# A change to a kernel

A Trainium2 kernel in raw Bass. Each change is traced through the code before it is run; then its result is given, and at the end why.

## The inputs

From the reference program:

~~~python
D_MODEL = 1024
BATCH = 1
SEQ = 256
DEPTH = 2
CHUNK = 64
N_MIXERS = 2
EPS = 1e-6
GDN_QK_HEADS = 8
GDN_V_HEADS = 16
GDN_HEAD_DIM = 128
GDN_QK_WIDTH = GDN_QK_HEADS * GDN_HEAD_DIM
GDN_V_WIDTH = GDN_V_HEADS * GDN_HEAD_DIM
GDN_CONV_CH = 2 * GDN_QK_WIDTH + GDN_V_WIDTH
GDN_IN_WIDTH = GDN_CONV_CH + GDN_V_WIDTH + 2 * GDN_V_HEADS
CONV_WIDTH = 4
FOX_HEADS = 16
FOX_HEAD_DIM = 64
FOX_WIDTH = FOX_HEADS * FOX_HEAD_DIM
FOX_IN_WIDTH = 4 * FOX_WIDTH + FOX_HEADS
Q_BLOCK = 128
N_LAYERS_A = (DEPTH + 1) // 2
N_LAYERS_B = DEPTH // 2
DEPTH_2 = 1
N_HEADS = 16
N_KV_HEADS = 2
GROUP = N_HEADS // N_KV_HEADS
HEAD_DIM = 64
WINDOW = 128
BLOCK = 128
ATTN_SCALE = 1.0 / math.sqrt(HEAD_DIM)
NEG_INF = -1e30
POOL_WINDOWS = (2, 4, 8, 16)
N_POOL_GROUPS = len(POOL_WINDOWS)
POOL_GROUP = 128
POOL_W = N_POOL_GROUPS * POOL_GROUP
Q_W = N_HEADS * HEAD_DIM
KV_W = N_KV_HEADS * HEAD_DIM
IN_W = Q_W + 2 * KV_W + POOL_W + 2 * D_MODEL
PEER_HEADS = 8
N_KEYS = 128
D_KEY = 256
def setup_inputs(seed=0):
    out = dict(first_inputs(seed))
    for name, value in second_inputs(seed + 1).items():
        if name != "x":
            out[name + "_2"] = value
    return out
def setup_inputs(seed=0):
    import zlib
    import numpy as np
    out = dict(_drawn_inputs(seed))
    spreads = {}
    factors = {'b_qn_w': 3.872, 'b_kn_w': 3.876, 'b_in_2': 2.671, 'attn_sinks_2': 6.22}
    for name, (base, spread) in spreads.items():
        noise = np.random.default_rng([zlib.crc32(name.encode()), seed]).standard_normal(out[name].shape)
        drawn = base * np.exp(spread * noise) if base else spread * noise
        out[name] = __import__('jax').numpy.asarray(drawn.astype(out[name].dtype))
    for name, factor in factors.items():
        out[name] = (out[name] * factor).astype(out[name].dtype)
    return out
~~~

## The kernel

This version passes the check below. Parts that the changes do not touch are left out, as marked.

~~~python
from contextlib import ExitStack
import concourse.bass as bass
from concourse import mybir
F32 = mybir.dt.float32
R32 = mybir.dt.float32r
B16 = mybir.dt.bfloat16
U32 = mybir.dt.uint32
ALU = mybir.AluOpType
ACT = mybir.ActivationFunctionType
AX_X = mybir.AxisListType.X
P = 128
D = 1024
KC = D // P
S = 256
TT = S // P
TW = 256
NEG = -1.0e30
GQ = 8
GV = 16
# ... lines 20 to 26 left out
N_ADA = 8
T_AIN = N_ADA
T_AOUT = T_AIN + 24
# ... lines 30 to 37 left out
def program(nc, x, c, norm_w, ada_w, ada_b, a_w_in, a_conv_w, a_A_log, a_dt_bias, a_norm_w, a_w_out,
# ... lines 39 to 42 left out
    with ctx:
# ... lines 44 to 47 left out
        AR = sb("arena", [P, 32768])
# ... lines 49 to 54 left out
        CONDR = sb("cond_rows", [P, KC, P])
        def at(off, n, tensor=AR):
            return tensor[:, off:off + n]
        RAW = [at(0, 2048, RAW01), at(2048, 2048, RAW01), at(28672, 2048), at(30720, 2048)]
        RAW = [r.rearrange("p (k n) -> p k n", k=KC) for r in RAW]
        X = at(0, 2048).rearrange("p (a n) -> p a n", a=TT)
        GATE = at(2048, 2048).rearrange("p (l n) -> p l n", l=2)
        BLK = at(4096, 8192).rearrange("p (b t) -> p b t", t=S)
        ZB = at(12288, 4096).rearrange("p (b t) -> p b t", t=S)
        T0 = 16384
# ... lines 65 to 72 left out
        ident = small(128)
        ones = small(128)
# ... lines 75 to 78 left out
        COLS = small(238)
        NSC = small(16).rearrange("p (l k) -> p l k", l=2)
        NSH = small(16).rearrange("p (l k) -> p l k", l=2)
        eps6 = small(1)
# ... lines 83 to 87 left out
        MC = small(16)
        MC2 = small(2)
# ... lines 90 to 101 left out
        NGT = pshare[:, 0:32].rearrange("p (c h) -> p c h", c=2)
        BT = pshare[:, 32:64].rearrange("p (c h) -> p c h", c=2)
        EGT = pshare[:, 64:80]
        NBE = pshare[:, 80:96]
# ... lines 106 to 110 left out
        ps = [ctx.enter_context(nc.psum_tensor(f"ps{b}", [P, 512], F32)) for b in range(8)]
        x_in, vec_in, rows_in, bias_in = sem("x_in"), sem("vec_in"), sem("rows_in"), sem("bias_in")
        gate_in = sem("gate_in")
        raw_in = [sem(f"raw_in{s}") for s in range(4)]
        raw_free = sem("raw_free")
# ... lines 116 to 118 left out
        ada_free = sem("ada_free")
# ... lines 120 to 123 left out
        mod_T, mod_cols, mod_diag, gate_ready = (
# ... lines 125 to 133 left out
        g_sq, g_sum, g_ln, g_rn, g_norm, g_qk, g_kk, g_k0, g_k0s, g_kks = (
# ... lines 135 to 137 left out
        h_gb, h_row, h_eg, h_dta, h_dt, h_lt, h_xt, h_xm, h_xT, h_x0, h_vs, h_vT, h_bv, h_kd = (
            sem("h_gb"), sem("h_row"), sem("h_eg"), sem("h_dta"), sem("h_dt"), sem("h_lt"), sem("h_xt"),
            sem("h_xm"), sem("h_xT"), sem("h_x0"), sem("h_vs"), sem("h_vT"), sem("h_bv"), sem("h_kd"))
        h_p, h_pm, h_d, h_xx = sem("h_p"), sem("h_pm"), sem("h_d"), sem("h_xx")
        h_at, h_qd = sem("h_at"), sem("h_qd")
        h_s3, h_c3, h_o, h_os, h_sq, h_oss, h_oln, h_orn, h_og, h_out = (
            sem("h_s3"), sem("h_c3"), sem("h_o"), sem("h_os"), sem("h_sq"), sem("h_oss"), sem("h_oln"),
            sem("h_orn"), sem("h_og"), sem("h_out"))
# ... lines 146 to 168 left out
        def raw_count(base, i, u):
            n = base + u
            quads = 48 * ((n - T_WQ) // 4 + 1) if n >= T_WQ else 0
            gates = (0, 0, 32 + 16 * GQ, 32)[n % 4] if n >= T_AOUT else 0
            return 16 * i + (16 * (n // 4 + 1) + gates + quads)
        def w_slot(base, u):
# ... lines 175 to 180 stand in the diff
            return tile_no(base, i, u) - (8 if base >= T_BIN else 0)
        def bank(base, u):
            return ps[(base - N_ADA + u) % 2]
        def conv_col(tap, b):
            return COLS[:, tap * 32 + b:tap * 32 + b + 1]
        CW, CN, CB, CP, CMX, CFF, CAN, CQN, CKN, CC = 0, 128, 144, 174, 178, 186, 194, 195, 196, 197
        CADA = 206
        VEC_ROWS = 110
        S1 = at(T0, 128)
        S2 = AR[:, T0 + 128:T0 + 256]
        vec_rows = [(norm_w.rearrange("l (k p) -> (l k) p", p=P), 16), (b_in.rearrange("a (k p) -> (a k) p", p=P), 30),
                    (pool_scale.rearrange("a (k p) -> (a k) p", p=P), 4), (ln_mix_g.rearrange("a (k p) -> (a k) p", p=P), 8),
                    (ln_ffn_g.rearrange("a (q k i) -> (a k) q i", q=4, k=KC), 8), (a_norm_w, 1)]
        def bcast(ap, n):
            return ap.unsqueeze(1).broadcast_to([P, n, ap.shape[1]])
# ... lines 196 to 202 stand in the diff
        CR = [two(at(T0 + 5120 + 512 * s_, 512)) for s_ in range(2)]
        CY = [two(at(T0 + 6144 + 512 * s_, 512)) for s_ in range(2)]
        BG = at(T0 + 10752, 512)
        TLY = AR[0:16, T0 + 9984:T0 + 10240]
# ... lines 207 to 213 stand in the diff
        for g_ in range(2):
# ... lines 215 to 229 stand in the diff
        aQ = two(at(aq + 1024, 512))
        aK, aVS = at(aq + 1536, 256), at(aq + 1792, 256)
        aVP = at(aq + 2048, 512).rearrange("p (a g n) -> p a g n", a=2, g=2)
        aNC = two(at(aq + 2560, 512))
        aPR = [at(aq + 3072 + 384 * g_, 384) for g_ in range(2)]
        aPT = [at(aq + 3840 + 384 * g_, 384) for g_ in range(2)]
# ... lines 236 to 288 left out
        def _(sp):
# ... lines 290 to 341 left out
            for u in range(4):
                if u < 2:
                    sp.wait_ge(lo_ready, T_AOUT - N_ADA - 1 + u)
                else:
                    sp.wait_ge(raw_free, 4 + N_ADA + u - 1)
                src = ada_w[0][:, 2 * D + TW * u:2 * D + TW * u + TW]
                sp.dma_start(RAW[2 + u % 2], src.rearrange("(k p) n -> p k n", p=P)).then_inc(raw_in[2 + u % 2], 16)
            with sp.Fori(0, GQ) as i:
                sp.wait_ge(raw_free, i + (8 + N_ADA))
                sp.dma_start(RAW[2], ada_w[1][:, bass.ds(TW * i, TW)].rearrange("(k p) n -> p k n", p=P)).then_inc(raw_in[2], 16)
            sp.wait_ge(raw_free, 8 + N_ADA + GQ)
            sp.wait_ge(g_qk, 2 * GQ)
            sp.wait_ge(h_vs, GV)
            for u in range(4):
                src = ada_w[1][:, 2 * D + TW * u:2 * D + TW * u + TW]
# ... lines 357 to 362 stand in the diff
                    load(T_BIN, i, u, b_w_in[0], 4 * TW * i + TW * u)
            for u in range(4):
                load(T_BOUT, 0, u, b_w_out[0], TW * u)
            sp.wait_ge(x_ready, 2)
            sp.dma_start(FNW, first_final_w.unsqueeze(0).broadcast_to([P, D])).then_inc(fn_in, 16)
            with sp.Fori(0, 3) as i:
# ... lines 369 to 480 left out
        def _(act):
# ... lines 482 to 544 left out
            def convolve(i, n):
# ... lines 546 to 549 left out
                for b in range(2):
                    act.activation(CY[n % 2][:, b, :], CR[n % 2][:, b, :], ACT.Copy,
                                   scale=COLS[:, bass.ds(8 * i + (2 * n + b + 96), 1)]).then_inc(cv_y, 1)
# ... lines 553 to 567 left out
            act.activation(EGT, NGT[:, 1, :], ACT.Exp, scale=-1.0).then_inc(tail_act, 1)
            act.wait_ge(cv_out, 16)
            def squares_a(j, g):
                act.activation(SQ[g][:, 0:256], BLK[:, bass.ds(j, 1), :], ACT.Square).then_inc(g_sq, 1)
                act.activation(SQ[g][:, 256:512], BLK[:, bass.ds(j + 8, 1), :], ACT.Square).then_inc(g_sq, 1)
            def norms_a(i, more=True):
                for g in range(2):
                    act.wait_ge(g_norm, 4 * i + (2 * g + 2))
                    act.wait_ge(g_sum, 2 * i + (g + 1))
                    act.activation(RN[g], ps[6 + g][:, :], ACT.Ln, bias=eps6).then_inc(g_ln, 1)
                    if more:
                        squares_a(2 * i + (g + 2), g)
                for g in range(2):
                    act.wait_ge(g_ln, 2 * i + (g + 3))
                    act.activation(RN[g], RN[g], ACT.Exp, scale=-0.5).then_inc(g_rn, 1)
            act.sem_inc(g_ln, 2)
            for g in range(2):
                squares_a(g, g)
# ... lines 586 to 643 stand in the diff
                for u in range(4):
                    hi(T_AOUT + 4 * kh, 0, u + 1)
            norm(1, lambda k: NSC[:, 1, k:k + 1], lambda k: NSH[:, 1, k:k + 1], eps6, 32, 3)
            with act.Fori(0, 3) as i:
                for u in range(4):
                    hi(T_BIN, i, u + 1)
                    product(T_BIN, i, u)
                    act.activation(BLK[:, bass.ds(8 * i + 2 * u, 2), :], bank(T_BIN, u)[:, :], ACT.Copy).then_inc(bank_free, 1)
            for u in range(12, 16):
                hi(T_BIN, 0, u + 1)
                product(T_BIN, 0, u)
                act.activation(BLK[:, 2 * u:2 * u + 2, :], bank(T_BIN, u)[:, :], ACT.Silu).then_inc(bank_free, 1)
# ... lines 656 to 659 left out
            act.activation(fE, fL, ACT.Exp, scale=-1.0).then_inc(b_g, 1)
# ... lines 661 to 673 left out
            def attention(i, it0, layer_b, more=True):
                if layer_b and more:
                    squares(i + 1)
                for g in range(2):
# ... lines 678 to 682 left out
                    if not layer_b:
                        act.activation(ESK[:, g, :], NM[:, g, :], ACT.Exp,
                                       bias=sink[:, bass.ds(2 * i + (2 * it0 - 16 + g), 1)]).then_inc(a_sk, 1)
# ... lines 686 to 702 left out
            def project(u0, i, u, func):
                hi(T_CIN + u0, i, u + 1, k=kof(T_CIN + u0 + u + 1) if u0 + u + 1 == 15 else KC)
                product(T_CIN + u0, i, u)
                for b in range(2):
                    blk = 8 * i + (2 * (u0 + u) + b)
                    ins = act.activation(BLK[:, bass.ds(blk, 1), :], bank(T_CIN + u0, u)[:, b * S:b * S + S], func,
                                         bias=COLS[:, bass.ds(blk + CB, 1)])
# ... lines 710 to 727 left out
            for j in range(4):
                act.activation(PO[:, j, :], ps[4 + j // 2][:, (j % 2) * S:(j % 2) * S + S], ACT.Copy,
                               scale=COLS[:, CP + j:CP + j + 1]).then_inc(c_pos, 1)
# ... lines 731 to 815 left out
        def _(v):
# ... lines 817 to 864 left out
            def modulation(l, shift, scale, n):
                bias = COLS[:, CADA + 16 * l:CADA + 16 * l + 16]
# ... lines 867 to 885 left out
            def gates(l, banks):
                for h in range(2):
                    v.tensor_tensor(GATE[:, l, 512 * h:512 * h + 512], GATE[:, l, 512 * h:512 * h + 512], banks[h][:, :],
                                    ALU.add).then_inc(gate_ready, 1)
# ... lines 890 to 906 left out
            with v.Fori(0, 4) as i:
                for u in range(4):
                    lo(T_AIN, i, u + 2)
                    v.wait_ge(cv_y, 8 * i + 2 * u + 2)
                    for n, (tap, b) in enumerate(((2, 0), (2, 1), (1, 0), (1, 1), (0, 0), (0, 1))):
# ... lines 912 to 914 left out
                        v.scalar_tensor_tensor(CY[u % 2][:, b, sh:S], CR[u % 2][:, b, 0:S - sh],
                                               COLS[:, bass.ds(8 * i + (2 * u + b + 32 * tap), 1)],
                                               CY[u % 2][:, b, sh:S], ALU.mult, ALU.add).then_inc(cv_acc, 1)
# ... lines 918 to 924 left out
            v.scalar_tensor_tensor(NBE, BT[:, 1, :], -1.0, EGT, ALU.mult, ALU.mult).then_inc(tail_nbe, 1)
            v.wait_ge(masks_a, 1)
            v.wait_ge(tail_nbe, 1)
            v.sem_inc(g_norm, 4)
            with v.Fori(0, GQ // 2) as i:
                for g in range(2):
                    v.wait_ge(g_rn, 2 * i + (g + 1))
                    q, k = BLK[:, bass.ds(2 * i + g, 1), :], BLK[:, bass.ds(2 * i + (g + 8), 1), :]
# ... lines 933 to 1012 stand in the diff
                split_x(1 + kh, ZB[:, 8 * kh:8 * kh + 8, :])
                for u in range(4):
                    lo(T_AOUT + 4 * kh, 0, u + 1)
            v.wait_ge(tile_done, 32 + 2)
            v.wait_ge(gate_ready, 2)
            for t in range(TT):
                for h in range(2):
                    v.tensor_tensor(RES, ps[2 + 2 * t + h][:, :], GATE[:, 0, h * 512:h * 512 + 512], ALU.mult).then_inc(aout_T, 1)
                    v.wait_ge(aout_T, 2 * t + h + 1)
                    v.tensor_tensor(X[:, t, h * 512:h * 512 + 512], X[:, t, h * 512:h * 512 + 512], RES, ALU.add).then_inc(res_m, 1)
                    v.wait_ge(res_m, 2 * t + h + 1)
            v.sem_inc(x_ready, 1)
# ... lines 1025 to 1028 left out
            v.wait_ge(raw_free, 8 + N_ADA + GQ + 4)
# ... lines 1030 to 1060 left out
            def values(j):
                v.wait_ge(a_vt, j + 1)
                for g in range(2):
                    v.tensor_copy(aVP[:, :, g, 64 * g:64 * g + 64], two(ps[7][:, 0:256])[:, :, 64 * g:64 * g + 64]).then_inc(a_vp, 1)
            def attention(i, it0, layer_b, more=True):
# ... lines 1066 to 1093 left out
                if layer_b:
                    zb = BLK[:, bass.ds(i + 24, 1), :]
# ... lines 1096 to 1321 left out
        def _(pe):
            mm = pe.matmul
# ... lines 1324 to 1393 left out
            pe.wait_ge(bank_free, 2 + T_AOUT - N_ADA)
            def gate_rows(w, bank, u):
                for kk in range(KC):
                    ins = mm(bank[:, (u % 2) * TW:(u % 2) * TW + TW], CONDR[:, kk, :], w[:, kk, :],
                             start=(kk == 0), stop=(kk == KC - 1))
                ins.then_inc(raw_free, 1)
            for i in range(GQ // 2):
                for g in range(2):
                    pe.wait_ge(g_sq, 4 * i + (2 * g + 2))
# ... lines 1403 to 1483 stand in the diff
                    pe.wait_ge(h_orn, GV)
                for u in range(4):
                    slot = w_slot(T_AOUT, u)
                    pe.wait_ge(lo_ready, tile_no(T_AOUT + 4 * kh, 0, u))
                    for t in range(TT):
                        o = ps[2 + 2 * t + u // 2][:, (u % 2) * TW:(u % 2) * TW + TW]
# ... lines 1490 to 1610 left out
            def scores(i, u):
                pe.wait_ge(bank_free, product_no(T_WQ, i, u) + 2)
                pe.wait_ge(sc_out, 4 * i + (u + 1))
                for t in range(TT):
                    for q in range(2):
                        ins = mm(ps[2 + u % 2][:, (2 * t + q) * P:(2 * t + q) * P + P], QP[:, u % 2, q * S + t * P:q * S + t * P + P],
                                 SKT[:, bass.ds(8 * i + (2 * u + q), 1), :].rearrange("p a k -> p (a k)"), start=True, stop=True)
                ins.then_inc(sc_ready, 1)
# ... lines 1619 to 1674 left out
def kernel(**inputs):
# ... lines 1676 to 1680 left out
    for name in _NAMES:
        a = np.ascontiguousarray(inputs[name])
        arrays[f"in_{name}"] = a
        args.append(nc.dram_tensor(f"in_{name}", a.shape, mybir.dt.from_np(a.dtype), kind="ExternalInput").ap())
    args.append(nc.dram_tensor("out_x", (1, S, D), F32, kind="ExternalOutput").ap())
# ... lines 1686 to 1688 left out
~~~

## The check

Each version is built for the chip and then run in the instruction-level simulator with its race detector on. The run must end, and the outputs must be finite and agree with the reference within bounds. A version can fail by a data race, a semaphore race, a deadlock, NaN or inf, wrong values, a read of memory that it has not written, or a refusal by the build. The simulator fills memory that was never written with NaN and refuses most reads of bytes that still belong to an earlier tile. The race detector takes semaphore waits and drains, with what follows from them, as order. Queue order serves between TensorE's matmuls and transposes, except in the row-tile case below; on another engine it does not order a compute instruction's write after an earlier compute instruction's read, whatever the distance. It also counts as data races, when nothing orders them, two engines on one PSUM bank and 32-partition quadrant, reads included; two matmuls from different row tiles of one tiling mode into one bank and quadrant; and two Pool instructions in which different Q7 cores both read or both write the same 16 partitions, the cores being counted from each operand's start partition. A wait on an engine's compute instruction covers its earlier compute instructions. Most reads of SBUF or PSUM bytes last written under another tensor's name are refused, padding included.

## Change 1, to the kernel above

~~~diff
--- before.py
+++ after.py
@@ -175,6 +175,23 @@
             return (base - N_ADA + u) % 2
         def nth(i, g, n=1, stage=0, stages=1, more=0):
             return 2 * n * stages * i + (2 * n * stage + n * (g + 1) + more)
+        class Round:
+            def __init__(self, at_, i=None):
+                self.at, self.i, self.side = at_, i, at_ % 2
+            def count(self, each, more=0):
+                if self.i is None:
+                    return each * self.at + more
+                return 2 * each * self.i + (each * self.at + more)
+            def nth(self, g, n=1, stage=0, stages=1, more=0):
+                return self.count(2 * n * stages, 2 * n * stage + n * (g + 1) + more)
+            def back(self, n):
+                return Round(self.at - n, self.i)
+        def rounds(inner, eng):
+            inner(Round(0), None, Round(1))
+            with eng.Fori(0, GQ // 2 - 1) as i:
+                inner(Round(1, i), Round(0, i), Round(2, i))
+                inner(Round(2, i), Round(1, i), Round(3, i))
+            inner(Round(GQ - 1), Round(GQ - 2), None)
         def tile_no(base, i, u):
             return 4 * i + (base - N_ADA + u + 1)
         def product_no(base, i, u):
@@ -196,7 +213,7 @@
         off = [T0]
         def temp(n):
             off[0] += n
-            assert off[0] <= T0 + 9984, off[0]
+            assert off[0] <= T0 + 10496, off[0]
             return at(off[0] - n, n)
         def two(ap):
             return ap.rearrange("p (a b) -> p a b", a=2)
@@ -207,7 +224,7 @@
         TLE = AR[0:16, T0 + 10240:T0 + 10496]
         TLL = AR[0:16, T0 + 10496:T0 + 10752]
         SQ, RN = [temp(512)], [temp(512)]
-        QT, KT = temp(256), temp(256)
+        QT, KT = temp(256), [temp(256)]
         K0 = temp(128)
         KKs, KQs = two(temp(256)), two(temp(256))
         GBh, DT, KKb, LT, AT, QD, Pm, BV, XX, VN, S1h, KD, R1 = ([], [], [], [], [], [], [], [], [], [], [], [], [])
@@ -215,15 +232,27 @@
             for lst, n in ((GBh, 512), (DT, 256), (KKb, 256), (LT, 256), (AT, 256), (QD, 128), (Pm, 256), (BV, 256),
                            (XX, 512), (VN, 256), (S1h, 128), (KD, 128), (R1, 128)):
                 lst.append(temp(n))
+        LT, AT, QD, BV, XX, KD = [LT], [AT], [QD], [BV], [XX], [KD]
         SQ.append(GBh[0])
         RN.append(GBh[1])
-        VS, OS, SQo, RNo = Pm, DT, KKb, LT
+        SQo = RNo = VN
         LMASK = at(27648, 1024)
         nm1T = LMASK[:, 0:128]
         lvl = [LMASK[:, 128 * (j + 1):128 * (j + 2)] for j in range(6)]
         negu = temp(128)
         strict = temp(128)
-        DIAG = two(at(26624, 256))
+        for lst, n in ((AT, 256), (QD, 128), (KD, 128)):
+            lst.append([temp(n) for g_ in range(2)])
+        KT.append(temp(256))
+        XX.append([at(30720 + 512 * g_, 512) for g_ in range(2)])
+        LT.append([at(31744 + 256 * g_, 256) for g_ in range(2)])
+        BV.append([at(32256 + 256 * g_, 256) for g_ in range(2)])
+        A2 = [ps[0][:, 0:256], ps[1][:, 0:256]]
+        B2 = [ps[0][:, 256:512], ps[1][:, 256:512]]
+        ROWS = [ps[6], ps[7]]
+        OS = [[XX[p_][g_][:, 0:256] for g_ in range(2)] for p_ in range(2)]
+        VS = [[XX[p_][g_][:, 256:512] for g_ in range(2)] for p_ in range(2)]
+        DIAG = two(at(26880, 256))
         GATEW = [at(4096 + 2048 * u, 2048).rearrange("p (k n) -> p k n", k=KC) for u in range(4)]
         aq = T0 + 4096
         aSQ, aRN = at(aq, 512), at(aq + 512, 512)
@@ -357,6 +386,8 @@
                 sp.dma_start(GATEW[u], src.rearrange("(k p) n -> p k n", p=P)).then_inc(gate_in, 16)
             for kh in range(2):
                 for u in range(2 if kh == 0 else 0, 4):
+                    if kh == 0 and u == 3:
+                        sp.wait_ge(h_out, 2 + GV)
                     load(T_AOUT + 4 * kh, 0, u, a_w_out[0, kh * D:(kh + 1) * D, :], TW * u)
             with sp.Fori(0, 4) as i:
                 for u in range(4):
@@ -586,58 +617,74 @@
             with act.Fori(0, GQ // 2 - 1) as i:
                 norms_a(i)
             norms_a(GQ // 2 - 1, False)
-            def values(j):
-                for g in range(2):
-                    act.activation(VS[g], BLK[:, bass.ds(2 * j + (16 + g), 1), :], ACT.Copy).then_inc(h_vs, 1)
-            def heads(i, more=True):
-                for g in range(2):
-                    act.wait_ge(h_row, nth(i, g))
-                    act.activation(QD[g], ps[3 + 2 * g][:, 128:256], ACT.Exp).then_inc(h_eg, 1)
-                act.wait_ge(g_k0, i + 1)
-                act.activation(K0, ps[6][:, 0:128], ACT.Copy).then_inc(g_k0s, 1)
-                for g in range(2):
-                    act.wait_ge(h_dta, nth(i, g))
+            def values(r):
+                for g in range(2):
+                    act.activation(VS[r.side][g], BLK[:, bass.ds(r.count(2, 16 + g), 1), :], ACT.Copy).then_inc(h_vs, 1)
+            def setup_rows(r):
+                act.wait_ge(g_k0, r.count(1, 1))
+                act.activation(K0, ps[7][:, 0:128], ACT.Copy).then_inc(g_k0s, 1)
+                for g in range(2):
+                    act.wait_ge(h_row, r.nth(g))
+                    act.activation(QD[r.side][g], ROWS[g][:, 128:256], ACT.Exp).then_inc(h_eg, 1)
+                for g in range(2):
+                    act.wait_ge(h_dta, r.nth(g))
                     for cc in range(2):
                         act.activation(two(DT[g])[:, cc, :], two(DT[g])[:, cc, :], ACT.Exp,
-                                       bias=NGT[:, cc, bass.ds(2 * i + g, 1)]).then_inc(h_dt, 1)
-                for g in range(2):
-                    act.wait_ge(h_vT, nth(i, g))
+                                       bias=NGT[:, cc, bass.ds(r.count(2, g), 1)]).then_inc(h_dt, 1)
+            def setup_v(r):
+                for g in range(2):
+                    act.wait_ge(h_vT, r.nth(g))
                     for cc in range(2):
-                        act.activation(two(BV[g])[:, cc, :], ps[2 + 2 * g][:, cc * 128:cc * 128 + 128], ACT.Copy,
-                                       scale=BT[:, cc, bass.ds(2 * i + g, 1)]).then_inc(h_bv, 1)
-                act.wait_ge(g_k0s, i + 1)
-                for g in range(2):
-                    act.wait_ge(h_dt, nth(i, g, 2))
-                    act.activation(KD[g], K0, ACT.Copy, scale=two(DT[g])[:, 0, 127:128]).then_inc(h_kd, 1)
-                for g in range(2):
-                    act.wait_ge(h_xT, nth(i, g))
-                    act.activation(XX[g][:, 0:256], ps[2 + 2 * g][:, 0:256], ACT.Copy).then_inc(h_x0, 1)
-                for g in range(2):
-                    act.wait_ge(h_s3, nth(i, g, 1, 0, 4))
-                    act.activation(VN[g][:, 0:128], ps[2 + 2 * g][:, 0:128], ACT.Copy).then_inc(h_c3, 1)
-                for g in range(2):
-                    act.wait_ge(h_s3, nth(i, g, 1, 1, 4))
-                    act.activation(S1h[g], ps[2 + 2 * g][:, 128:256], ACT.Copy).then_inc(h_c3, 1)
-                for g in range(2):
-                    act.wait_ge(h_s3, nth(i, g, 1, 3, 4))
-                    act.activation(VN[g][:, 128:256], ps[3 + 2 * g][:, 128:256], ACT.Copy).then_inc(h_c3, 1)
-                for g in range(2):
-                    act.wait_ge(h_o, nth(i, g))
-                    act.activation(OS[g], ps[2 + 2 * g][:, 0:256], ACT.Copy).then_inc(h_os, 1)
-                    act.activation(SQo[g], ps[2 + 2 * g][:, 0:256], ACT.Square).then_inc(h_sq, 1)
-                if more:
-                    values(i + 1)
-                for g in range(2):
-                    act.wait_ge(h_oss, nth(i, g))
-                    act.activation(RNo[g], ps[3 + 2 * g][:, 0:256], ACT.Ln, scale=1.0 / P, bias=eps6).then_inc(h_oln, 1)
-                    act.wait_ge(h_oln, nth(i, g, more=2))
+                        act.activation(two(BV[r.side][g])[:, cc, :], A2[g][:, cc * 128:cc * 128 + 128], ACT.Copy,
+                                       scale=BT[:, cc, bass.ds(r.count(2, g), 1)]).then_inc(h_bv, 1)
+                act.wait_ge(g_k0s, r.count(1, 1))
+                for g in range(2):
+                    act.wait_ge(h_dt, r.nth(g, 2))
+                    act.activation(KD[r.side][g], K0, ACT.Copy, scale=two(DT[g])[:, 0, 127:128]).then_inc(h_kd, 1)
+            def setup_x0(r):
+                for g in range(2):
+                    act.wait_ge(h_xT, r.nth(g))
+                    act.activation(XX[r.side][g][:, 0:256], A2[g], ACT.Copy).then_inc(h_x0, 1)
+            def finish_states(r):
+                for g in range(2):
+                    act.wait_ge(h_s3, r.nth(g, 1, 0, 4))
+                    act.activation(VN[g][:, 0:128], A2[g][:, 0:128], ACT.Copy).then_inc(h_c3, 1)
+                for g in range(2):
+                    act.wait_ge(h_s3, r.nth(g, 1, 1, 4))
+                    act.activation(S1h[g], A2[g][:, 128:256], ACT.Copy).then_inc(h_c3, 1)
+                for g in range(2):
+                    act.wait_ge(h_s3, r.nth(g, 1, 3, 4))
+                    act.activation(VN[g][:, 128:256], B2[g][:, 128:256], ACT.Copy).then_inc(h_c3, 1)
+            def finish_out(r):
+                for g in range(2):
+                    act.wait_ge(h_o, r.nth(g))
+                    act.activation(OS[r.side][g], A2[g], ACT.Copy).then_inc(h_os, 1)
+                    act.activation(SQo[g], A2[g], ACT.Square).then_inc(h_sq, 1)
+                for g in range(2):
+                    act.wait_ge(h_oss, r.nth(g))
+                    act.activation(RNo[g], B2[g], ACT.Ln, scale=1.0 / P, bias=eps6).then_inc(h_oln, 1)
+                    act.wait_ge(h_oln, r.nth(g))
                     act.activation(RNo[g], RNo[g], ACT.Exp, scale=-0.5).then_inc(h_orn, 1)
-            act.sem_inc(h_oln, 2)
+            def inner(i, f, n):
+                if f:
+                    finish_states(f)
+                if n:
+                    values(n)
+                if f:
+                    finish_out(f)
+                if n:
+                    setup_rows(n)
+                    setup_v(n)
+                    setup_x0(n)
             act.wait_ge(g_norm, 4 + 2 * GQ)
-            values(0)
-            with act.Fori(0, GQ - 1) as i:
-                heads(i)
-            heads(GQ - 1, False)
+            values(Round(0))
+            setup_rows(Round(0))
+            setup_v(Round(0))
+            setup_x0(Round(0))
+            act.wait_ge(raw_free, 8 + N_ADA)
+            rounds(inner, act)
+            finish_states(Round(GQ - 1))
+            finish_out(Round(GQ - 1))
             for kh in range(2):
                 act.wait_ge(h_out, 2 + GV)
                 split_x(1 + kh, ZB[:, 8 * kh:8 * kh + 8, :], 24 + 4 * kh)
@@ -933,80 +980,128 @@
                     v.scalar_tensor_tensor(q, q, P ** -0.5, RN[g][:, 0:256].unsqueeze(1), ALU.mult, ALU.mult).then_inc(g_norm, 1)
                     v.tensor_tensor(k, k, RN[g][:, 256:512].unsqueeze(1), ALU.mult).then_inc(g_norm, 1)
             v.wait_ge(g_norm, 4 + 2 * GQ)
-            def begin(j):
-                v.tensor_scalar(QT.unsqueeze(1), BLK[:, bass.ds(j, 1), :], 1.0, None, ALU.mult).then_inc(g_qk, 1)
-                v.tensor_scalar(KT.unsqueeze(1), BLK[:, bass.ds(j + 8, 1), :], 1.0, None, ALU.mult).then_inc(g_qk, 1)
-                for g in range(2):
-                    v.tensor_scalar(GBh[g], BG, ident[:, bass.ds(2 * j + g, 1)], None, ALU.mult).then_inc(h_gb, 1)
-            def heads(i, more=True):
-                for g in range(2):
-                    v.wait_ge(h_eg, nth(i, g))
-                    v.wait_ge(h_out, nth(i, g))
-                    v.tensor_tensor(two(DT[g]), two(ps[3 + 2 * g][:, 0:256]), bcast(negu, 2), ALU.add).then_inc(h_dta, 1)
-                    v.tensor_copy(KKb[g], ps[3 + 2 * g][:, 256:512]).then_inc(h_xm, 1)
-                v.wait_ge(g_kk, i + 1)
-                v.tensor_tensor(KKs, two(ps[7][:, 0:256]), bcast(strict, 2), ALU.mult).then_inc(g_kks, 1)
-                v.tensor_copy(KQs, two(ps[7][:, 256:512])).then_inc(g_kks, 1)
-                v.wait_ge(g_kks, 2 * i + 2)
-                for g in range(2):
-                    v.wait_ge(h_xm, nth(i, g, 1, 0, 3))
-                    v.tensor_tensor(two(KKb[g]), two(KKb[g]), KKs, ALU.mult).then_inc(h_xm, 1)
-                v.wait_ge(g_qk, 2 * i + 2)
-                for g in range(2):
-                    v.tensor_tensor(QD[g], QD[g], QT[:, 128:256], ALU.mult).then_inc(h_qd, 1)
-                for g in range(2):
-                    v.wait_ge(h_dt, nth(i, g, 2))
-                    v.wait_ge(h_xm, nth(i, g, 1, 1, 3))
-                    v.tensor_tensor(LT[g], KKb[g], DT[g], ALU.mult).then_inc(h_lt, 1)
-                    v.tensor_tensor(two(AT[g]), KQs, two(DT[g]), ALU.mult).then_inc(h_at, 1)
-                for g in range(2):
-                    v.wait_ge(h_lt, nth(i, g))
-                    xt = two(XX[g][:, 256:512])
-                    v.tensor_tensor(xt, two(LT[g]), bcast(nm1T, 2), ALU.mult).then_inc(h_xm, 1)
-                for g in range(2):
-                    v.wait_ge(h_xm, nth(i, g, 1, 2, 3))
-                    xt = two(XX[g][:, 256:512])
+            def begin(r):
+                if r.at:
+                    v.wait_ge(g_kk, r.count(1))
+                    v.wait_ge(h_row, r.count(2))
+                v.tensor_scalar(QT.unsqueeze(1), BLK[:, bass.ds(r.count(1), 1), :], 1.0, None, ALU.mult).then_inc(g_qk, 1)
+                v.tensor_scalar(KT[r.side].unsqueeze(1), BLK[:, bass.ds(r.count(1, 8), 1), :], 1.0, None, ALU.mult).then_inc(g_qk, 1)
+                for g in range(2):
+                    v.tensor_scalar(GBh[g], BG, ident[:, bass.ds(r.count(2, g), 1)], None, ALU.mult).then_inc(h_gb, 1)
+            def decays(r):
+                if r.at:
+                    v.wait_ge(h_kd, r.count(2))
+                for g in range(2):
+                    v.wait_ge(h_eg, r.nth(g))
+                    v.tensor_tensor(two(DT[g]), two(ROWS[g][:, 0:256]), bcast(negu, 2), ALU.add).then_inc(h_dta, 1)
+            def keys(r):
+                v.wait_ge(g_kk, r.count(1, 1))
+                v.tensor_tensor(KKs, two(ps[6][:, 0:256]), bcast(strict, 2), ALU.mult).then_inc(g_kks, 1)
+                v.tensor_copy(KQs, two(ps[6][:, 256:512])).then_inc(g_kks, 1)
+            def betas(r):
+                v.wait_ge(g_kks, r.count(2, 2))
+                for g in range(2):
+                    v.tensor_tensor(two(KKb[g]), two(ROWS[g][:, 256:512]), KKs, ALU.mult).then_inc(h_xm, 1)
+            def lowers(r):
+                for g in range(2):
+                    v.wait_ge(h_dt, r.nth(g, 2))
+                    v.wait_ge(h_xm, r.nth(g, 1, 0, 2))
+                    v.tensor_tensor(LT[r.side][g], KKb[g], DT[g], ALU.mult).then_inc(h_lt, 1)
+            def starts(r):
+                for g in range(2):
+                    v.wait_ge(h_lt, r.nth(g))
+                    v.wait_ge(h_vT, r.nth(g))
+                    xt = two(XX[r.side][g][:, 256:512])
+                    v.tensor_tensor(xt, two(LT[r.side][g]), bcast(nm1T, 2), ALU.mult).then_inc(h_xm, 1)
+                for g in range(2):
+                    v.wait_ge(h_xm, r.nth(g, 1, 1, 2))
+                    xt = two(XX[r.side][g][:, 256:512])
                     v.tensor_tensor(xt, xt, bcast(ident, 2), ALU.add).then_inc(h_xt, 1)
-                v.wait_ge(raw_free, i + (8 + N_ADA + 1))
-                v.tensor_tensor(DIAG, two(ps[0][:, 0:TW]), bcast(ident, 2), ALU.mult).then_inc(ada_free, 1)
-                v.wait_ge(ada_free, i + 11)
+            def scores(r):
+                v.wait_ge(g_qk, r.count(2, 2))
+                for g in range(2):
+                    v.tensor_tensor(two(AT[r.side][g]), KQs, two(DT[g]), ALU.mult).then_inc(h_at, 1)
+                for g in range(2):
+                    v.wait_ge(h_eg, r.nth(g))
+                    v.tensor_tensor(QD[r.side][g], QD[r.side][g], QT[:, 128:256], ALU.mult).then_inc(h_qd, 1)
+            def mask_level(r, j):
+                for g in range(2):
+                    v.wait_ge(h_p, r.nth(g, 1, j, 6))
+                    v.tensor_tensor(two(Pm[g]), two(ps[2 + 2 * g][:, 0:256]), bcast(lvl[j], 2), ALU.mult).then_inc(h_pm, 1)
+            def close_level(r, j):
+                for g in range(2):
+                    v.wait_ge(h_d, r.nth(g, 1, j, 6))
+                    a = 0 if j < 5 else 256
+                    xx = XX[r.side][g][:, a:512]
+                    v.tensor_tensor(xx, xx, ps[3 + 2 * g][:, a:512], ALU.subtract).then_inc(h_xx, 1)
+            def remainder(r):
+                for g in range(2):
+                    v.wait_ge(h_s3, r.nth(g, 1, 2, 4))
+                    v.wait_ge(h_bv, r.nth(g, 2))
+                    v.scalar_tensor_tensor(R1[g], B2[g][:, 0:128], NBE[:, bass.ds(r.count(2, g), 1)],
+                                           BV[r.side][g][:, 128:256], ALU.mult, ALU.add).then_inc(h_og, 1)
+            def normed(r):
+                for g in range(2):
+                    v.wait_ge(h_orn, r.nth(g))
+                    v.wait_ge(h_os, r.nth(g))
+                    os_ = OS[r.side][g]
+                    v.scalar_tensor_tensor(os_, os_, COLS[:, CAN:CAN + 1], RNo[g], ALU.mult, ALU.mult).then_inc(h_og, 1)
+                for g in range(2):
+                    v.wait_ge(h_og, r.nth(g, 1, 1, 2))
+                    zb = ZB[:, bass.ds(r.count(2, g), 1), :]
+                    v.tensor_tensor(zb, OS[r.side][g].unsqueeze(1), zb, ALU.mult).then_inc(h_out, 1)
+            def modulator(r):
+                v.wait_ge(raw_free, r.count(1, 8 + N_ADA + 1))
+                v.tensor_tensor(DIAG, two(ps[6][:, 0:TW]), bcast(ident, 2), ALU.mult).then_inc(ada_free, 1)
+                v.wait_ge(ada_free, r.count(1, 11))
                 v.tensor_reduce(MC2, DIAG, AX_X, ALU.add).then_inc(mod_diag, 1)
-                v.wait_ge(mod_diag, 2 * i + 9)
-                v.tensor_scalar(MC[:, bass.ds(2 * i, 2)], MC2, 1.0, None, ALU.mult).then_inc(mod_diag, 1)
-                for g in range(2):
-                    v.wait_ge(h_x0, nth(i, g))
-                for j in range(6):
-                    for g in range(2):
-                        v.wait_ge(h_p, nth(i, g, 1, j, 6))
-                        v.tensor_tensor(two(Pm[g]), two(ps[2 + 2 * g][:, 0:256]), bcast(lvl[j], 2), ALU.mult).then_inc(h_pm, 1)
-                    for g in range(2):
-                        v.wait_ge(h_d, nth(i, g, 1, j, 6))
-                        a = 0 if j < 5 else 256
-                        v.tensor_tensor(XX[g][:, a:512], XX[g][:, a:512], ps[3 + 2 * g][:, a:512],
-                                        ALU.subtract).then_inc(h_xx, 1)
-                for g in range(2):
-                    v.wait_ge(h_s3, nth(i, g, 1, 2, 4))
-                    v.wait_ge(h_bv, nth(i, g, 2))
-                    v.scalar_tensor_tensor(R1[g], ps[3 + 2 * g][:, 0:128], NBE[:, bass.ds(2 * i + g, 1)],
-                                           BV[g][:, 128:256], ALU.mult, ALU.add).then_inc(h_og, 1)
-                if more:
-                    begin(i + 1)
-                for g in range(2):
-                    v.wait_ge(h_orn, nth(i, g))
-                    v.wait_ge(h_os, nth(i, g))
-                    v.scalar_tensor_tensor(OS[g], OS[g], COLS[:, CAN:CAN + 1], RNo[g], ALU.mult, ALU.mult).then_inc(h_og, 1)
-                for g in range(2):
-                    v.wait_ge(h_og, nth(i, g, 1, 1, 2))
-                    zb = ZB[:, bass.ds(2 * i + g, 1), :]
-                    v.tensor_tensor(zb, OS[g].unsqueeze(1), zb, ALU.mult).then_inc(h_out, 1)
+                v.wait_ge(mod_diag, r.count(2, 9))
+                v.tensor_scalar(MC[:, bass.ds(r.count(2), 2)], MC2, 1.0, None, ALU.mult).then_inc(mod_diag, 1)
+            def inner(i, f, n):
+                mask_level(i, 0)
+                close_level(i, 0)
+                mask_level(i, 1)
+                if f:
+                    remainder(f)
+                close_level(i, 1)
+                mask_level(i, 2)
+                if n:
+                    begin(n)
+                close_level(i, 2)
+                mask_level(i, 3)
+                if n:
+                    keys(n)
+                close_level(i, 3)
+                mask_level(i, 4)
+                if n:
+                    decays(n)
+                    betas(n)
+                close_level(i, 4)
+                if n:
+                    lowers(n)
+                mask_level(i, 5)
+                if n:
+                    starts(n)
+                close_level(i, 5)
+                if n:
+                    scores(n)
+                if f:
+                    normed(f)
+                modulator(i)
             v.sem_inc(h_out, 2)
-            begin(0)
+            begin(Round(0))
             v.wait_ge(bias_in, 32)
             v.wait_ge(raw_free, 8 + N_ADA)
-            gates(0, ps[0:2])
-            with v.Fori(0, GQ - 1) as i:
-                heads(i)
-            heads(GQ - 1, False)
+            gates(0, (ps[3], ps[5]))
+            keys(Round(0))
+            decays(Round(0))
+            betas(Round(0))
+            lowers(Round(0))
+            starts(Round(0))
+            scores(Round(0))
+            rounds(inner, v)
+            remainder(Round(GQ - 1))
+            normed(Round(GQ - 1))
             v.wait_ge(mod_diag, 8 + 2 * GQ)
             modulation(1, MC[:, 0:8], MC[:, 8:16], 4)
             for kh in range(2):
@@ -1403,81 +1498,141 @@
                     pe.wait_ge(g_ln, 2 * i + (g + 1))
                     mm(ps[6 + g][:, :], ones, SQ[g], start=True, stop=True).then_inc(g_sum, 1)
                 pe.wait_ge(raw_in[2 + i % 2], 16 * (T_AOUT // 4 + 1 + i // 2))
-                gate_rows(RAW[2 + i % 2], ps[i // 2], i)
+                gate_rows(RAW[2 + i % 2], ps[3 + 2 * (i // 2)], i)
             pe.wait_ge(tail_nbe, 1)
-            with pe.Fori(0, GQ) as i:
-                A_ = [ps[2], ps[4]]
-                B_ = [ps[3], ps[5]]
-                for g in range(2):
-                    pe.wait_ge(h_gb, nth(i, g))
-                    pe.wait_ge(h_oln, nth(i, g))
-                    mm(B_[g][:, :], ones, GBh[g], start=True, stop=True).then_inc(h_row, 1)
-                pe.wait_ge(g_qk, 2 * i + 2)
+            A_, B_ = [ps[2], ps[4]], [ps[3], ps[5]]
+            def setup_rows(r):
+                pe.wait_ge(g_kks, r.count(2, 2))
+                pe.wait_ge(g_k0s, r.count(1, 1))
+                for g in range(2):
+                    pe.wait_ge(h_gb, r.nth(g))
+                    mm(ROWS[g][:, :], ones, GBh[g], start=True, stop=True).then_inc(h_row, 1)
+            def setup_keys(r):
+                pe.wait_ge(g_qk, r.count(2, 2))
+                pe.wait_ge(ada_free, r.count(1, 9))
+                if r.at:
+                    pe.wait_ge(h_eg, r.count(2))
+                    pe.wait_ge(h_xm, r.count(4))
                 for cc in range(2):
-                    kc = KT[:, cc * 128:cc * 128 + 128]
-                    mm(ps[7][:, cc * 128:cc * 128 + 128], kc, kc, start=True, stop=True)
-                    ins = mm(ps[7][:, 256 + cc * 128:384 + cc * 128], kc, QT[:, cc * 128:cc * 128 + 128], start=True, stop=True)
+                    kc = KT[r.side][:, cc * 128:cc * 128 + 128]
+                    mm(ps[6][:, cc * 128:cc * 128 + 128], kc, kc, start=True, stop=True)
+                    ins = mm(ps[6][:, 256 + cc * 128:384 + cc * 128], kc, QT[:, cc * 128:cc * 128 + 128], start=True, stop=True)
                 ins.then_inc(g_kk, 1)
-                pe.transpose(ps[6][:, 0:128], KT[:, 0:128], ident).then_inc(g_k0, 1)
-                for g in range(2):
-                    pe.wait_ge(h_vs, nth(i, g))
+                pe.transpose(ps[7][:, 0:128], KT[r.side][:, 0:128], ident).then_inc(g_k0, 1)
+            def setup_values(r, f):
+                for g in range(2):
+                    pe.wait_ge(h_vs, r.nth(g))
+                    if f:
+                        pe.wait_ge(h_orn, f.nth(g))
                     for cc in range(2):
-                        ins = pe.transpose(A_[g][:, cc * 128:cc * 128 + 128], VS[g][:, cc * 128:cc * 128 + 128], ident)
+                        ins = pe.transpose(A2[g][:, cc * 128:cc * 128 + 128], VS[r.side][g][:, cc * 128:cc * 128 + 128], ident)
                     ins.then_inc(h_vT, 1)
-                pe.wait_ge(raw_in[2], 16 * i + 16 * (T_AOUT // 4 + 3))
-                pe.wait_ge(ada_free, i + 10)
-                pe.wait_ge(gate_ready, 2)
+            def setup_x0(r):
+                for g in range(2):
+                    pe.wait_ge(h_bv, r.nth(g, 2))
+                    pe.wait_ge(h_xt, r.nth(g))
+                    for cc in range(2):
+                        ins = pe.transpose(A2[g][:, cc * 128:cc * 128 + 128], XX[r.side][g][:, 256 + cc * 128:384 + cc * 128], ident)
+                    ins.then_inc(h_xT, 1)
+            def modulator(r, n):
+                if n:
+                    pe.wait_ge(h_eg, n.nth(0))
+                    pe.wait_ge(h_xm, n.nth(0, 1, 0, 2))
+                pe.wait_ge(raw_in[2], r.count(16, 16 * (T_AOUT // 4 + 3)))
+                pe.wait_ge(ada_free, r.count(1, 10))
                 for kk in range(KC):
-                    ins = mm(ps[0][:, 0:TW], CONDR[:, kk, :], RAW[2][:, kk, :], start=(kk == 0), stop=(kk == KC - 1))
+                    ins = mm(ps[6][:, 0:TW], CONDR[:, kk, :], RAW[2][:, kk, :], start=(kk == 0), stop=(kk == KC - 1))
                 ins.then_inc(raw_free, 1)
-                for g in range(2):
-                    pe.wait_ge(h_bv, nth(i, g, 2))
-                    pe.wait_ge(h_xt, nth(i, g))
+            def level_p(r, j):
+                for g in range(2):
+                    if j == 0:
+                        pe.wait_ge(h_x0, r.nth(g))
+                    else:
+                        pe.wait_ge(h_xx, r.nth(g, 1, j - 1, 6))
                     for cc in range(2):
-                        ins = pe.transpose(A_[g][:, cc * 128:cc * 128 + 128], XX[g][:, 256 + cc * 128:384 + cc * 128], ident)
-                    ins.then_inc(h_xT, 1)
-                for j in range(6):
-                    for g in range(2):
-                        if j == 0:
-                            pe.wait_ge(h_x0, nth(i, g))
-                        else:
-                            pe.wait_ge(h_xx, nth(i, g, 1, j - 1, 6))
-                        for cc in range(2):
-                            ins = mm(A_[g][:, cc * 128:cc * 128 + 128], LT[g][:, cc * 128:cc * 128 + 128],
-                                     XX[g][:, cc * 128:cc * 128 + 128], start=True, stop=True)
-                        ins.then_inc(h_p, 1)
-                    for g in range(2):
-                        pe.wait_ge(h_pm, nth(i, g, 1, j, 6))
-                        for cc in range(2):
-                            pm = Pm[g][:, cc * 128:cc * 128 + 128]
-                            xt = XX[g][:, 256 + cc * 128:384 + cc * 128]
-                            if j < 5:
-                                mm(B_[g][:, cc * 128:cc * 128 + 128], xt, pm, start=True, stop=True)
-                            ins = mm(B_[g][:, 256 + cc * 128:384 + cc * 128], pm, xt, start=True, stop=True)
-                        ins.then_inc(h_d, 1)
-                for g in range(2):
-                    pe.wait_ge(h_xx, nth(i, g, 1, 5, 6))
-                    mm(A_[g][:, 0:128], XX[g][:, 256:384], BV[g][:, 0:128], start=True, stop=True).then_inc(h_s3, 1)
-                for g in range(2):
-                    pe.wait_ge(h_c3, nth(i, g, 1, 0, 3))
-                    pe.wait_ge(h_kd, nth(i, g))
-                    mm(A_[g][:, 128:256], KD[g], VN[g][:, 0:128], start=True, stop=True).then_inc(h_s3, 1)
-                for g in range(2):
-                    pe.wait_ge(h_c3, nth(i, g, 1, 1, 3))
-                    mm(B_[g][:, 0:128], KT[:, 128:256], S1h[g], start=True, stop=True).then_inc(h_s3, 1)
-                for g in range(2):
-                    pe.wait_ge(h_og, nth(i, g, 1, 0, 2))
-                    mm(B_[g][:, 128:256], XX[g][:, 384:512], R1[g], start=True, stop=True).then_inc(h_s3, 1)
-                for g in range(2):
-                    pe.wait_ge(h_c3, nth(i, g, 1, 2, 3))
-                    pe.wait_ge(h_qd, nth(i, g))
-                    pe.wait_ge(h_at, nth(i, g))
-                    mm(A_[g][:, 0:128], VN[g][:, 0:128], AT[g][:, 0:128], start=True, stop=True)
-                    mm(A_[g][:, 128:256], S1h[g], QD[g], start=True, stop=False)
-                    mm(A_[g][:, 128:256], VN[g][:, 128:256], AT[g][:, 128:256], start=False, stop=True).then_inc(h_o, 1)
-                for g in range(2):
-                    pe.wait_ge(h_sq, nth(i, g))
-                    mm(B_[g][:, 0:256], ones, SQo[g], start=True, stop=True).then_inc(h_oss, 1)
+                        ins = mm(A_[g][:, cc * 128:cc * 128 + 128], LT[r.side][g][:, cc * 128:cc * 128 + 128],
+                                 XX[r.side][g][:, cc * 128:cc * 128 + 128], start=True, stop=True)
+                    ins.then_inc(h_p, 1)
+            def level_d(r, j):
+                for g in range(2):
+                    pe.wait_ge(h_pm, r.nth(g, 1, j, 6))
+                    for cc in range(2):
+                        pm = Pm[g][:, cc * 128:cc * 128 + 128]
+                        xt = XX[r.side][g][:, 256 + cc * 128:384 + cc * 128]
+                        if j < 5:
+                            mm(B_[g][:, cc * 128:cc * 128 + 128], xt, pm, start=True, stop=True)
+                        ins = mm(B_[g][:, 256 + cc * 128:384 + cc * 128], pm, xt, start=True, stop=True)
+                    ins.then_inc(h_d, 1)
+            def finish(r, step, after=None):
+                for g in range(2):
+                    if step == 0:
+                        pe.wait_ge(h_xx, r.nth(g, 1, 5, 6))
+                        pe.wait_ge(h_bv, r.nth(g, 2))
+                        if after:
+                            pe.wait_ge(h_x0, after.nth(g))
+                        mm(A2[g][:, 0:128], XX[r.side][g][:, 256:384], BV[r.side][g][:, 0:128], start=True, stop=True).then_inc(h_s3, 1)
+                    elif step == 1:
+                        pe.wait_ge(h_c3, r.nth(g, 1, 0, 3))
+                        pe.wait_ge(h_kd, r.nth(g))
+                        mm(A2[g][:, 128:256], KD[r.side][g], VN[g][:, 0:128], start=True, stop=True).then_inc(h_s3, 1)
+                    elif step == 2:
+                        pe.wait_ge(h_c3, r.nth(g, 1, 1, 3))
+                        mm(B2[g][:, 0:128], KT[r.side][:, 128:256], S1h[g], start=True, stop=True).then_inc(h_s3, 1)
+                    elif step == 3:
+                        pe.wait_ge(h_og, r.nth(g, 1, 0, 2))
+                        mm(B2[g][:, 128:256], XX[r.side][g][:, 384:512], R1[g], start=True, stop=True).then_inc(h_s3, 1)
+                    elif step == 4:
+                        pe.wait_ge(h_c3, r.nth(g, 1, 2, 3))
+                        pe.wait_ge(h_qd, r.nth(g))
+                        pe.wait_ge(h_at, r.nth(g))
+                        mm(A2[g][:, 0:128], VN[g][:, 0:128], AT[r.side][g][:, 0:128], start=True, stop=True)
+                        mm(A2[g][:, 128:256], S1h[g], QD[r.side][g], start=True, stop=False)
+                        mm(A2[g][:, 128:256], VN[g][:, 128:256], AT[r.side][g][:, 128:256], start=False, stop=True).then_inc(h_o, 1)
+                    else:
+                        pe.wait_ge(h_sq, r.nth(g))
+                        mm(B2[g], ones, SQo[g], start=True, stop=True).then_inc(h_oss, 1)
+            def inner(i, f, n):
+                if f:
+                    finish(f, 0, i)
+                level_p(i, 0)
+                if f:
+                    finish(f, 1)
+                level_d(i, 0)
+                if f:
+                    finish(f, 2)
+                level_p(i, 1)
+                level_d(i, 1)
+                if f:
+                    finish(f, 3)
+                level_p(i, 2)
+                if f:
+                    finish(f, 4)
+                level_d(i, 2)
+                if f:
+                    finish(f, 5)
+                level_p(i, 3)
+                if n:
+                    setup_keys(n)
+                level_d(i, 3)
+                if n:
+                    setup_rows(n)
+                level_p(i, 4)
+                if n:
+                    setup_values(n, f)
+                level_d(i, 4)
+                modulator(i, n)
+                level_p(i, 5)
+                level_d(i, 5)
+                if n:
+                    setup_x0(n)
+            setup_keys(Round(0))
+            setup_rows(Round(0))
+            setup_values(Round(0), None)
+            setup_x0(Round(0))
+            pe.wait_ge(gate_ready, 2)
+            rounds(inner, pe)
+            for step in range(6):
+                finish(Round(GQ - 1), step)
             for kh in range(2):
                 x_round[0] = 1 + kh
                 if kh == 0:
~~~

### Trace

1. Hunks in order.
- `Round`/`rounds`: round counters. `rounds` runs round 0, three trips covering rounds 1 to 6, then round 7.
- `temp` limit raised to T0+10496. `KT`, `LT`, `AT`, `QD`, `BV`, `XX`, `KD` become two-sided, with side 1 of XX/LT/BV at 30720..32768. `SQo = RNo = VN`. `OS` and `VS` are halves of XX. DIAG moves to 26880. `A2`/`B2` are the halves of ps[0] and ps[1], and `ROWS` is ps[6], ps[7].
- sp: `h_out` wait before the u == 3 load.
- ScalarE: head work split into values/setup/finish; `h_oln` base removed.
- VectorE: the same split; `h_xm` goes to two stages; `modulator` reads ps[6].
- TensorE: gate rows into ps[3]/ps[5]; setup, levels and `finish` interleaved over three rounds.

2. Space. SQ, RN 1024; QT, KT 512; K0 128; KKs, KQs 512: 2176. Each g adds 3328, giving 8832. negu and strict: 9088. Second AT 512, QD 256, KD 256, KT 256: 10368, under 10496. The top is column 26752; DIAG 26880..27136 ends where BG starts (T0+10752 = 27136). The temps now cover TLY/TLE and DIAG covers TLL; the tail feeds NBE, and VectorE and TensorE wait on `tail_nbe`. Part of the tail code is left out.

3. Side 1 lies on RAW[3] (30720..32768). Does ScalarE or VectorE write it while gate weights are read? ScalarE runs `act.wait_ge(raw_free, 8 + N_ADA)` before `rounds`, and its first side-1 write is `values(Round(1))`. VectorE waits the same count before `gates`. At the other end the u == 3 load waits `h_out` 18 = 2 + 16, the last increment of `normed(Round(7))`. Both close.

4. Counters. `Round(2, i)` gives `2*each*i + 2*each`, so i = 0 is round 2 and i = 2 is round 6; `Round(3, 2)` is round 7. `h_xm` per round is betas 2 then starts 2: round 1 betas reach 5, 6 and starts 7, 8, matching `nth(g,1,0,2)` and `nth(g,1,1,2)`. `h_oln` without its base: round 0 waits 1 and 2, matching its own increments.

5. ps[6]/ps[7]. `setup_keys(n)` waits `ada_free` n+9. Modulator k leaves it at 11+k, so modulator n-2 has been read. It also waits all `h_eg` and `h_xm` of n-1. `setup_rows` waits `g_kks` and `g_k0s`. `modulator(i, n)` waits `h_eg` and the betas `h_xm` for g = 0; decays precede betas on VectorE, and a wait on an engine's compute instruction covers its earlier compute instructions. These banks close.

6. ps[3]/ps[5]: gate rows are read by `gates`, and TensorE waits `gate_ready` 2 before level 0. Earlier users of these banks are left out.

7. ps[0]/ps[1] in a middle round. Steps 1, 2 and 4 of `finish` wait `h_c3`, step 3 waits `h_og`, step 5 waits `h_sq`. `setup_values(n, f)` waits `h_orn` of f, which covers ScalarE's Ln read of `B2[g]`. `setup_x0` waits `h_bv`. The next step 0 waits `h_x0`. This closes while n exists.

8. The same banks in the last trip, i = 7, f = 6, n = None. `setup_values` is skipped, so no TensorE wait on `h_orn` of round 6 remains. The following `finish(Round(7), 0)` writes `A2[g]` after only `h_xx` (round 7, stage 5) and `h_bv` (round 7). `after` is None.
- ScalarE increments `h_bv` of round 7 in its inner(6), before `finish_out(6)` in inner(7).
- VectorE increments that `h_xx` in `close_level(i, 5)`, which stands before `normed(f)`, the function that waits `h_orn`.
- `modulator(7, None)` waits only `raw_in` and `ada_free` 17, from round 6's modulator.

So ScalarE's read `act.activation(RNo[g], B2[g], ACT.Ln` of round 6 and TensorE's write of `A2[g]` for round 7 are unordered in one bank. The Trainium skill's PSUM page makes two engines in one bank and quadrant a collision even at disjoint columns.

9. VN, now shared with RNo. Is VectorE's read of RNo ordered before ScalarE's next write of VN? First possible meeting: VectorE inner(1) ends with `normed(0)`, reading `RNo[g]` = `VN[g]`. ScalarE inner(2) starts with `finish_states(1)`: `act.wait_ge(h_s3, r.nth(g, 1, 0, 4))`, value 9 for g = 0, then `act.activation(VN[g][:, 0:128], A2[g][:, 0:128]`.
- `h_s3` 9 comes from TensorE `finish(1, 0, 2)`. It waits `h_xx` of round 1 stage 5, `h_bv` of round 1 and `h_x0` of round 2.
- That `h_xx` is incremented by `close_level(i, 5)`, before `scores(n)` and `normed(f)` on VectorE.
- `h_x0` of round 2 leads through `h_xT` to `h_xt`, from `starts(2)`, which is earlier still.
- ScalarE's other waits in inner(1) after `finish_out(0)` are `g_k0`, `h_row`, `h_dta`, `h_vT`, `h_dt`, `h_xT`; none is incremented at or after `normed(0)`.
- TensorE's `modulator(1, 2)` waits `ada_free` 11, from VectorE's modulator of round 0, in inner(0).

`h_out`, which follows the read, is awaited by ScalarE only after all rounds. No edge reaches ScalarE, so this write after read is unordered. VectorE has scores and normed still to run, while TensorE may start step 0 as soon as `h_xx` arrives.

10. Is SQo itself guarded? ScalarE's Square into VN waits `h_o`, after TensorE's reads of VN. Ln waits `h_oss`, after TensorE's read of SQo. VectorE's reader is uncovered.

11. VS and OS in XX. `values(n)` writes `XX[n.side][256:512]` after `finish_states(f)`, whose last wait is h_s3 stage 3, after TensorE's reads of 256:384 and 384:512 by f. OS writes 0:256 after `h_o`. VectorE's `starts` waits `h_vT`. ScalarE's `setup_x0(n)` writes `XX[n.side][0:256]`, the OS half of f = n-2. Its `h_xT` descends from `starts(n)`, while `normed(f)` on that same OS comes later on VectorE: in inner(1), `setup_x0(2)` on ScalarE can overwrite OS[0] around `normed(0)`. TensorE's `setup_x0(n)` waits `h_bv` and `h_xt` only, so this pair is unordered too.

12. Deadlock. No traced wait depends on a later increment on its own engine: `normed(f)` waits `h_orn`, produced by `finish_out(f)` before ScalarE's setup of n, and TensorE's step 5 precedes `setup_keys(n)`. No cycle appears.

13. Ranking: the OS overwrite in inner(1) is met first, then VN at the start of ScalarE's inner(2), then the ps[0]/ps[1] conflict in the last trip. All three lack a semaphore path on every schedule, so a race report is expected before any value comparison.

Verdict before the run: it fails with a data race (chance of passing: 4 in 100).

### Result

The version failed with a data race.

~~~text
RaceCondition: Single-core race (core 0)
WRITE(arena) without proper synchronization with prior op WRITE(arena) which is DVE instruction #291, but this WRITE is only synchronized with DVE instructions through #283.
Prior Instruction I-3301 : DVE TensorScalarPtr wait:S[h_os]>=R[DVE_tmp_3297] out=[dt.float32@arena_set+20736:[[32768, 128], [1, 256]]] in=[dt.float32@arena_set+20736:[[32768, 128], [1, 256]], dt.float32@small_set+770:[[2624, 128], [1, 1]], dt.float32@arena_set+21248:[[32768, 128], [1, 256]]] op0=AluOpType.mult reverse0=False op1=AluOpType.mult reverse1=False apply_transpose=False is_tensor_scalar_addr=False is_scalar_tensor_tensor=True is_tensor_tensor_scan=False negate_second_output=False  update:S[h_og]++1
Current Instruction I-1262 : ACT Activation wait:S[h_xT]>=R[Activation_tmp_1182] out=[dt.float32@arena_set+20736:[[32768, 128], [1, 256]]] in=[dt.float32@ps0_set:[[512, 128], [1, 256]], 0, 1, 0] func=ActivationFunctionType.Copy  update:S[h_x0]++1
~~~

## Trying a fix

Step 11 found it: column 20736 is `OS[0][0]`, the first half of `XX[0][0]`; `normed` writes it on `h_os` (DVE #291), and `setup_x0` overwrites it on `h_xT`, ordered only through #283. Steps 9 and 8 name the siblings, `VN` and the last-round bank. `h_out` and `h_orn` waits are missing.

~~~diff
--- before.py
+++ after.py
@@ -645,4 +645,6 @@
                 for g in range(2):
                     act.wait_ge(h_xT, r.nth(g))
+                    if r.at > 1:
+                        act.wait_ge(h_out, r.back(2).nth(g, more=2))
                     act.activation(XX[r.side][g][:, 0:256], A2[g], ACT.Copy).then_inc(h_x0, 1)
             def finish_states(r):
@@ -684,4 +686,5 @@
             act.wait_ge(raw_free, 8 + N_ADA)
             rounds(inner, act)
+            act.wait_ge(h_out, 2 * GQ)
             finish_states(Round(GQ - 1))
             finish_out(Round(GQ - 1))
@@ -1632,4 +1635,5 @@
             pe.wait_ge(gate_ready, 2)
             rounds(inner, pe)
+            pe.wait_ge(h_orn, 2 * GQ - 2)
             for step in range(6):
                 finish(Round(GQ - 1), step)
~~~

`h_out` starts at 2, so `r.back(2).nth(g, more=2)` reaches `normed` of two rounds before and covers both `OS` and `RNo` reads; 16 after `rounds` covers round 6 before `VN` is rewritten. `h_orn` 14 ends round 6's `Ln` reads. `normed` needs only ScalarE work ahead of `setup_x0` and TensorE levels ahead of its transposes, so no cycle appears. The remaining risk is a hidden conflict in later rounds or left-out tail code. Chance of passing: 82 in 100.

The patched version passed the check.

The pass confirms the patch as a whole, and it was not run on a chip. It cures the fault: `h_out` follows `normed(f)`'s last access to `OS`, and its first increment of a round follows both `RNo` reads. No run tested the tail waits, `h_out` 16 and `h_orn` 14, alone. It gives up the overlap of ScalarE's `setup_x0(n)` copy with VectorE's `close_level(i, 5)`, `scores(n)` and `normed(f)`.

## Why change 1 failed

Only waits and drains, with what follows from them, order two engines; that rule comes from the check. Before the change `OS` was `DT`, which VectorE itself rewrote after `v.wait_ge(h_out, nth(i, g))`. The Trainium skill's architecture page calls unsynchronised access to one memory a real hazard: ScalarE's copy may land before the in-place multiply has read `OS` or written it back, so a chip could get wrong values (not run).

The trace in hindsight. The forecast before the first run was right. Step 11 decided it, and the message bears it out.

Step 9 has two slips. In "VectorE inner(1) ends with `normed(0)`", `modulator(i)` comes after it; and the list of ScalarE's other waits omits `g_k0s`, which ScalarE itself increments. The finding stands.

Step 2 says that the temps cover TLY/TLE; they end at T0 + 10368, so they cover TLY and only the first half of TLE.

The VN overlap (step 9) and the ps[0]/ps[1] conflict (step 8) were never reported, so no run shows them; both follow from the printed waits. In the patched version the `h_out` wait in `setup_x0(n)` stands before the next `finish_states`, `h_out` 16 guards the last `VN` rewrite, and `h_orn` 14 guards the last bank write.

Step 3 took the slot of the u == 3 load from left-out lines; step 6 left earlier users of ps[3] and ps[5] open.

To carry over. When a pipelining change lets a late result share a buffer with a later round's input, follow the new writer's waits back to the other engine and check that they reach the old round's last access or a compute instruction or drain issued after it, including in the final trip where guarded waits vanish.
